# A change to a kernel

A Trainium2 kernel in Tile. Each change is traced through the code before it is run; then its result is given, and at the end why.

## The inputs

From the reference program:

~~~python
D_MODEL = 1024
BATCH = 1
SEQ = 256
DEPTH = 2
RWKV_HEADS = 8
RWKV_HEAD_DIM = 64
RWKV_WIDTH = RWKV_HEADS * RWKV_HEAD_DIM
DECAY_LORA = 64
ICLR_LORA = 64
GATE_LORA = 128
RWKV_GN_EPS = 64e-5
RWKV_COLS = 3 * RWKV_WIDTH + DECAY_LORA + ICLR_LORA + GATE_LORA
RWKV_SPLITS = (RWKV_WIDTH, 2 * RWKV_WIDTH, 3 * RWKV_WIDTH, 3 * RWKV_WIDTH + DECAY_LORA, 3 * RWKV_WIDTH + DECAY_LORA + ICLR_LORA)
NSA_Q_HEADS = 8
NSA_KV_HEADS = 2
NSA_GROUP = NSA_Q_HEADS // NSA_KV_HEADS
NSA_HEAD_DIM = 64
NSA_WIDTH = NSA_Q_HEADS * NSA_HEAD_DIM
CMP_STRIDE = 16
CMP_BLOCK = 2 * CMP_STRIDE
CMP_HIDDEN = 256
SEL_BLOCK = 64
SEL_TOPK = 16
WINDOW = 512
Q_BLOCK = 128
FORCE_SCORE = 1e4
NEG_INF = -1e30
ROPE_THETA = 500000.0
ROPE_DIM = NSA_HEAD_DIM // 4
KV_COLS = 6 * NSA_KV_HEADS * NSA_HEAD_DIM
NSA_GATE_COLS = 3 * NSA_Q_HEADS
MERGE_COLS = 2 * D_MODEL
IN_COLS = RWKV_COLS + NSA_WIDTH + KV_COLS + NSA_GATE_COLS + MERGE_COLS
N_EXPERTS = 16
N_GROUPS = 4
TOP_K = 2
D_EXPERT = 512
~~~

The reference program's inputs, by name, type and shape:

~~~text
x: float32 [1, 256, 1024]
c: float32 [1, 1024]
w_ada: float32 [2, 1024, 6144]
b_ada: float32 [2, 6144]
norm_g: float32 [2, 2, 1024]
w_in: float32 [2, 1024, 5144]
b_in: float32 [2, 5144]
rwkv_mu: float32 [2, 1792]
rwkv_w0: float32 [2, 512]
rwkv_w2: float32 [2, 64, 512]
rwkv_a0: float32 [2, 512]
rwkv_a2: float32 [2, 64, 512]
rwkv_g2: float32 [2, 128, 512]
rwkv_k_k: float32 [2, 512]
rwkv_k_a: float32 [2, 512]
rwkv_r_k: float32 [2, 8, 64]
rwkv_gn_g: float32 [2, 512]
rwkv_gn_b: float32 [2, 512]
qk_norm_g: float32 [2, 4, 64]
cmp_pos: float32 [2, 2, 32, 64]
cmp_w1: float32 [2, 2, 2048, 256]
cmp_w2: float32 [2, 2, 256, 64]
w_up_rwkv: float32 [2, 512, 1024]
w_up_nsa: float32 [2, 512, 1024]
w_out: float32 [2, 1024, 1024]
router_w: float32 [1024, 16]
router_b: float32 [16]
exp_w_gate: float32 [2, 16, 1024, 512]
exp_w_up: float32 [2, 16, 1024, 512]
exp_w_down: float32 [2, 16, 512, 1024]
~~~

## The kernel

This version passes the check below. Parts that the changes do not touch are left out, as marked.

~~~python
import itertools
import math
from contextlib import ExitStack, contextmanager
import numpy as np
import concourse.bass as bass
import concourse.tile as tile
from concourse import mybir
from concourse._compat import with_exitstack
F32 = mybir.dt.float32
F32R = mybir.dt.float32r
I32 = mybir.dt.int32
AF = mybir.ActivationFunctionType
ALU = mybir.AluOpType
AX = mybir.AxisListType
T = 256
D = 1024
L = 2
NK = D // 128
NE = 16
NPAIR = NE // 2
ORDER = (0, 1, 6, 7, 2, 3, 4, 5)
CAP = 64
LATER = 0
PW = (2,)
STEPS = "a p0 p1 a i0 a i1 k c0 a b p2 a i2 c1 h a p3 a i3 c2 a c3 a q z m4 r"
MS, MP, MQ = 0, 0, 0
XB = 4
RA_N, RB_N, RC_N = 3, 5, 6
NEG = -1e30
TINY = float(np.finfo(np.float32).tiny)
DEC = 0.5 * math.exp(-0.5)
GELU_C = math.sqrt(2.0 / math.pi)
MAGIC = float(0x5F3759DF)
V_ADA, V_NG, V_BIN, V_MU, V_W0, V_A0, V_KK, V_KA, V_RK, V_GNG, V_GNB, V_BM, V_C = (
    0, 48, 64, 78, 92, 96, 100, 104, 108, 112, 116, 120, 136)
NV = 144
C_ID, C_B64, C_TRI, C_SM, C_AM, C_CM, C_B8, C_LM = 0, 128, 256, 384, 640, 896, 1024, 1152
C_BM, C_DJ, C_IO, C_RM, C_LOW, C_COS, C_SIN, C_CC, C_CS, C_RI = (
    1536, 1552, 1560, 1816, 2072, 2088, 2104, 2120, 2128, 2136)
C_ST = 2138
NCST = 2170
R_B, R_G = 0, 1304
NR = 1304 + 256
M_WA, M_G2, M_C2, M_CP, M_WG = 0, 512, 1024, 1280, 1312
NM = 1312 + 192
def _rope(pos):
    inv = np.power(np.float32(500000.0), -np.arange(8, dtype=np.float32) * np.float32(2.0) / np.float32(16))
    ang = pos.astype(np.float32)[:, None] * inv[None, :].astype(np.float32)
    return np.cos(ang).astype(np.float32), np.sin(ang).astype(np.float32)
def _constants():
    c = np.zeros((128, NCST), np.float32)
# ... lines 52 to 81 left out
    c[:32, C_CC:C_CC + 8] = np.tile(co, (2, 1))
    c[:32, C_CS:C_CS + 8] = np.tile(si, (2, 1))
    c[:, C_ST:C_ST + 32] = (p % 32)[:, None] == np.arange(32)[None, :]
    c[:, C_RI] = p >= 31
    c[:, C_RI + 1] = 1.0
    return c
@with_exitstack
def tile_trunk(ctx: ExitStack, tc: tile.TileContext, a: dict, layers=L, dump=None):
    nc = tc.nc
    ve, ac, po, pe, sp = nc.vector, nc.scalar, nc.gpsimd, nc.tensor, nc.sync
    dump = dump or (lambda *x: None)
    cst = ctx.enter_context(tc.tile_pool(name="cst", bufs=1))
    ringa = ctx.enter_context(tc.tile_pool(name="ringa", bufs=RA_N, reuse_waits="tile"))
    ringd = ctx.enter_context(tc.tile_pool(name="ringd", bufs=1, reuse_waits="tile"))
    lay = ctx.enter_context(tc.tile_pool(name="lay", bufs=1))
    tn = ctx.enter_context(tc.tile_pool(name="tn", bufs=2))
    phase = {}
    def psum_phase(name, **bufs):
        if phase:
            phase["stack"].close()
        phase["stack"] = ExitStack()
        phase["pool"] = phase["stack"].enter_context(
            tc.tile_pool(name="ps" + name, bufs=2, space=bass.MemoryType.PSUM, reuse_waits="tile"))
        phase["bufs"] = bufs
    def ps(tag):
        return phase["pool"].tile([128, 512], F32, name="ps_" + tag, tag=tag, bufs=phase["bufs"][tag])
    C = cst.tile([128, NCST], F32, name="C")
    ac.dma_start(C[:, 0:128], a["cst"][:, 0:128])
    ident = C[:, C_ID:C_ID + 128]
    ones = cst.tile([128, 128], F32, name="ones")
    ve.memset(ones, 1.0)
    mhalf = cst.tile([128, 1], F32, name="mhalf")
    ve.memset(mhalf, -0.5)
    xT = cst.tile([128, NK, T], F32, name="xT")
    crow = cst.tile([128, D], F32, name="crow")
    rw = cst.tile([128, NK * NE + NE], F32, name="rw")
    @contextmanager
    def later(n):
        tc.cur_priority += n
        yield
        tc.cur_priority -= n
    def load(name, *idx, pool=None):
        w = (pool or ringa).tile([128, 2048], F32, name="w", tag="w")
        src = a[name]
        for i in idx:
            src = src[i]
        sp.dma_start(w, src)
        return w
    def rsqrt_n(x, n, pool, parts=128):
        it = pool.tile([128, n], I32, name="rs_i", tag=f"rs_i{n}")[:parts]
        h = pool.tile([128, n], F32, name="rs_h", tag=f"rs_h{n}")[:parts]
        t = pool.tile([128, n], F32, name="rs_t", tag=f"rs_t{n}")[:parts]
        ve.tensor_scalar(it, x.bitcast(I32), 1, None, op0=ALU.logical_shift_right)
# ... lines 135 to 137 left out
        for i in range(3):
            ve.tensor_mul(t, y, y)
            ve.tensor_mul(t, t, h)
            y2 = pool.tile([128, n], F32, name="rs_y", tag=f"rs_y{n}_{i % 2}")[:parts]
            ve.scalar_tensor_tensor(y2, t, 1.5, y, op0=ALU.add, op1=ALU.mult)
            y = y2
        return y
    def rsqrt(x, n, pool, parts=128):
        if n not in PW:
            return rsqrt_n(x, n, pool, parts)
        y = pool.tile([128, n], F32, name="rs", tag=f"rs{n}")[:parts]
        po.tensor_tensor(y, x, mhalf[:parts].to_broadcast([parts, n]), op=ALU.pow)
        return y
    def bc(ap, shape):
        return ap.to_broadcast(shape)
    def load_vec(l):
        v = lay.tile([128, NV], F32, name="vec", tag="vec", bufs=2)
        ac.dma_start(v, a["vec"][l])
        return v
    def ada_begin(v):
        cs = lay.tile([128, NK], F32, name="cs", tag="cs")
        ac.activation(cs, v[:, V_C:V_C + 8], AF.Tanh, scale=0.5)
        ve.tensor_scalar(cs, cs, 0.5, 0.5, op0=ALU.mult, op1=ALU.add)
        ve.tensor_mul(cs, cs, v[:, V_C:V_C + 8])
        return cs
    def ada_piece(l, ci, mod, v):
        for r in range(2):
            w = load("ada", l, ci, r, pool=ringd).rearrange("p (j k) -> p j k", j=2)
            for j in range(2):
                o = 4 * ci + 2 * r + j
                ve.tensor_tensor_reduce(w[:, j, :], w[:, j, :], crow, 1.0, 0.0, op0=ALU.mult, op1=ALU.add,
                                        accum_out=mod[:, o:o + 1])
        ve.tensor_add(mod[:, ci * 4:ci * 4 + 4], mod[:, ci * 4:ci * 4 + 4], v[:, V_ADA + ci * 4:V_ADA + ci * 4 + 4])
    def sumsq(p, d, sq):
        ac.activation(sq, xT[:, d, :], AF.Square)
        for tt in range(2):
            pe.matmul(p[:, tt * 128:tt * 128 + 128], lhsT=sq[:, tt * 128:tt * 128 + 128], rhs=ones,
                      start=(d == 0 and tt == 0), stop=(d == NK - 1), skip_group_check=True)
    def norm_rs(p):
        ms = tn.tile([128, 2], F32, name="ms", tag="ms")
        ve.tensor_scalar(ms, p[:, 0:256:128], 1.0 / D, 1e-6, op0=ALU.mult, op1=ALU.add)
        return rsqrt(ms, 2, tn)
    def norm_gain(v, which, mod, sc0):
        G = tn.tile([128, NK], F32, name="ng", tag="ng")
        ve.scalar_tensor_tensor(G, mod[:, sc0:sc0 + 8], 1.0, v[:, V_NG + 8 * which:V_NG + 8 * which + 8],
                                op0=ALU.add, op1=ALU.mult)
        return G
    def rs_rows(rs):
        rx = tn.tile([128, 2, 128], F32, name="rx", tag="rx", bufs=1)
        ve.tensor_copy(rx, bc(rs.unsqueeze(2), [128, 2, 128]))
        pr = ps("tr")
        for tt in range(2):
            pe.transpose(pr[:, tt * 128:tt * 128 + 128], rx[:, tt, :], ident)
        r = lay.tile([128, T], F32, name="rsb", tag="rsb")
        ac.activation(r, pr[:, 0:T], AF.Copy)
        return r
    def norm_apply(hT, pr, G, mod, sh0):
        for k in range(NK):
            h = hT[:, k, 0:T]
            ve.scalar_tensor_tensor(h, xT[:, k, :], G[:, k:k + 1], pr[:, 0:T], op0=ALU.mult, op1=ALU.mult)
            ac.activation(h, h, AF.Identity, bias=mod[:, sh0 + k:sh0 + k + 1])
    def split(hi, lo, x):
        ac.activation(hi, x, AF.Copy)
        ve.tensor_sub(lo, x, hi.bitcast(F32))
    def split_w(pool, w):
        wh, wl = [pool.tile([128, NK, 128], F32R, name=f"w2{i}", tag=f"w2{i}") for i in range(2)]
        split(wh, wl, w)
        return wh, wl
    def mm3(out, w2, x2, ks=range(NK)):
        for k in ks:
            for i, j in ((0, 0), (1, 0), (0, 1)):
                pe.matmul(out, lhsT=w2[i][:, k, :], rhs=x2[j][:, k, :], start=(k == ks[0] and not (i or j)),
                          stop=(k == ks[-1] and j == 1), skip_group_check=True)
    persist = {}
    psum_phase("A0", mm=2, tr=2, rw=2, sq=1, rc=1)
    v = load_vec(0)
    sp.dma_start(xT, a["x"])
    cs = ada_begin(v)
    pss = ps("sq")
    for k in range(NK):
        sq = tn.tile([128, T], F32, name="nt1", tag="nt1")
        sumsq(pss, k, sq)
    persist["pr"] = rs_rows(norm_rs(pss))
    mod = lay.tile([128, 48], F32, name="mod", tag="mod", bufs=2)
    with tc.tile_pool(name="start", bufs=8, reuse_waits="tile") as start:
        csx = start.tile([128, NK, 32], F32, name="csx", tag="csx", bufs=1)
        ve.tensor_copy(csx, bc(cs.unsqueeze(2), [128, NK, 32]))
        part = start.tile([128, 1], F32, name="part", tag="part", bufs=1)
        ve.memset(part, 1.0 / 32)
        for ci in range(4):
            p = ps("mm")
            for r in range(2):
                w = load("ada0", ci, r, pool=start)
                for j in range(4):
                    pe.matmul(p[32 * j:32 * j + 32, :], lhsT=csx[:, 4 * r + j], rhs=w[:, 512 * j:512 * j + 512],
                              start=(r == 0), stop=(r == 1), skip_group_check=True)
            rows_ = start.tile([128, 512], F32, name="adar", tag="adar", bufs=2)
            ac.activation(rows_, p, AF.Copy)
            p = ps("tr")
            for j in range(4):
                pe.matmul(p[:, j:j + 1], lhsT=rows_[:, 128 * j:128 * j + 128], rhs=part, start=True, stop=True)
            ve.tensor_add(mod[:, ci * 4:ci * 4 + 4], p[:, 0:4], v[:, V_ADA + ci * 4:V_ADA + ci * 4 + 4])
    persist["mod"], persist["vec"] = mod, v
    sp.dma_start(crow, a["c"].to_broadcast([128, D]))
    with tc.tile_pool(name="silu", bufs=1) as silu:
        t = silu.tile([128, D], F32, name="t")
        ac.activation(t, crow, AF.Tanh, scale=0.5)
        ve.tensor_scalar(t, t, 0.5, 0.5, op0=ALU.mult, op1=ALU.add)
        ve.tensor_mul(crow, crow, t)
    sp.dma_start(C[:, 128:], a["cst"][:, 128:])
    for l in range(layers):
        mod, v = persist["mod"], persist["vec"]
        todo = [(l, ci, mod, v) for ci in range(4, 12)]
        if l + 1 < layers:
            mod2, v2 = lay.tile([128, 48], F32, name="mod", tag="mod", bufs=2), load_vec(l + 1)
            persist["mod"], persist["vec"] = mod2, v2
            todo += [(l + 1, ci, mod2, v2) for ci in range(4)]
        hT = lay.tile([128, NK, T + 1], F32, name="hT", tag="hT")
        norm_apply(hT, persist["pr"], norm_gain(v, 0, mod, 8), mod, 0)
        dump(f"h{l}", hT[:, :, 0:T])
        P = ExitStack()
        wk = P.enter_context(tc.tile_pool(name=f"wk{l}", bufs=1, reuse_waits="tile"))
        row = wk.tile([128, NR], F32, name="row")
        mis = wk.tile([128, NM], F32, name="mis")
# ... lines 262 to 266 left out
        hv = wk.tile([128, 8], F32, name="hv")
        ve.tensor_scalar(hv, v[:, V_W0:V_W0 + 8], 0.5, None, op0=ALU.mult)
        hka = wk.tile([128, 8], F32, name="hka")
        ve.tensor_scalar(hka[:, 0:4], v[:, V_KA:V_KA + 4], 0.5, None, op0=ALU.mult)
        ve.tensor_scalar(hka[:, 4:8], v[:, V_KA:V_KA + 4], -0.5, 1.0, op0=ALU.mult, op1=ALU.add)
        omu = wk.tile([128, 28], F32, name="omu")
        ve.tensor_scalar(omu[:, 0:14], v[:, V_MU:V_MU + 14], -1.0, 1.0, op0=ALU.mult, op1=ALU.add)
        ve.tensor_mul(omu[:, 14:28], omu[:, 0:14], v[:, V_BIN:V_BIN + 14])
        hbm = wk.tile([128, 16], F32, name="hbm")
        ve.tensor_scalar(hbm, v[:, V_BM:V_BM + 16], 0.5, None, op0=ALU.mult)
        yaT = wk.tile([128, 4, T], F32, name="yaT")
        ybT = wk.tile([128, 4, T], F32, name="ybT")
        win = persist.pop("win", {})
        def wcol(ci, l=l, win=win):
            if ci not in win:
                win[ci] = load("win", l, ci).rearrange("p (k n) -> p k n", k=NK)
            return win[ci]
        NA = ExitStack()
        nka = NA.enter_context(tc.tile_pool(name=f"nka{l}", bufs=1, reuse_waits="tile", side="right"))
        RP = ExitStack()
        rk3 = RP.enter_context(tc.tile_pool(name=f"ri{l}", bufs=1, reuse_waits="tile", side="right"))
        rk2 = RP.enter_context(tc.tile_pool(name=f"rk{l}", bufs=1, reuse_waits="tile", side="right"))
        RQ = ExitStack()
        rk1 = RQ.enter_context(tc.tile_pool(name=f"rp{l}", bufs=1, reuse_waits="tile"))
        def rt(shape, name, bufs=1, dt=F32):
            return (rk3 if name in ("Xs", "TT", "Tm", "Al") else rk2).tile([128] + shape, dt, name=name, tag=name, bufs=bufs)
        def rp(shape, name, bufs=1, dt=F32):
            return rk1.tile([128] + shape, dt, name=name, tag=name, bufs=bufs)
        def proj(col, j, out):
            ci, o = col
            w = wcol(ci)
            p = ps("mm")
            for k in range(NK):
                pe.matmul(p[:, 0:T], lhsT=w[:, k, o:o + 128], rhs=hT[:, k, 0:T], start=(k == 0), stop=(k == NK - 1))
            pb = rp([T + 1], "pb", 2)
            po.memset(pb[:, 0:1], 0.0)
            ac.activation(pb[:, 1:T + 1], p[:, 0:T], AF.Identity, bias=v[:, V_BIN + j:V_BIN + j + 1])
            t = rp([T], "pbt")
            ac.activation(t, p[:, 0:T], AF.Identity, scale=omu[:, j:j + 1], bias=omu[:, 14 + j:15 + j])
            ve.scalar_tensor_tensor(out, pb[:, 0:T], v[:, V_MU + j:V_MU + j + 1], t, op0=ALU.mult, op1=ALU.add)
# ... lines 307 to 309 left out
        TL = rp([2, T], "TL")
# ... lines 311 to 317 left out
        ve.tensor_scalar(sgl, sgl, 0.5, 0.5, op0=ALU.mult, op1=ALU.add)
# ... lines 319 to 329 left out
        def prep(p):
# ... lines 331 to 348 left out
            GP = rt([4, 65], "GP", 2)
# ... lines 350 to 375 left out
            BK = rp([4, 128], "BK", 1)
# ... lines 377 to 379 left out
            AR, AT, RB = ARs[p % 2], ATs[p % 2], RBs[p % 2]
# ... lines 381 to 393 left out
            SC = rt([4, 256], "SC", 2)
# ... lines 395 to 407 left out
            UV = rt([4, 128], "UV", 2)
# ... lines 409 to 417 left out
        def inverse(p, AR, AT, RB, SC, UV, bkt, GP, gT, bon):
# ... lines 419 to 428 left out
            AB = rt([8, 4, 8], "AB", 1)
            ac.activation(AB.rearrange("p s c t -> p (s c t)"), pab[:, 0:256], AF.Copy)
            X = rt([4, 8], "X", 2)
# ... lines 432 to 436 left out
            TT = rt([4, 128], "TT", 2)
# ... lines 438 to 444 left out
            for li in range(3):
# ... lines 446 to 456 left out
                if li < 2:
                    Tm, TTn = rt([4, 128], "Tm", 2), rt([4, 128], "TT", 2)
                    ve.tensor_sub(TTn, TT, p24)
                    TT = TTn
# ... lines 461 to 469 left out
        def chain(p, TTd, AR, AT, RB, SC, UV, bkt, GP, gT, bon):
            S = None
            pRY, pUS = ps("sq"), ps("rc")
            pR, pY = pRY[:, 0:256], pRY[:, 256:512]
            for c in range(4):
# ... lines 475 to 501 left out
                if c:
                    pe.matmul(pY[:, c * 64:c * 64 + 64], lhsT=AR[:, c, 128:256], rhs=S, start=False, stop=True,
                              skip_group_check=True)
                if c < 3:
                    S = Sn
            pY4 = pY.rearrange("p (c i) -> p c i", c=4)
            mean = rt([4], "mean")
            ve.tensor_reduce(mean, pY4, axis=AX.X, op=ALU.add)
            ve.tensor_scalar(mean, mean, 1.0 / 64, None, op0=ALU.mult)
            yc = rt([8, 32], "adx", 1).rearrange("p (c x) n -> p c (x n)", c=4)
# ... lines 512 to 514 left out
            var = rt([4], "var")
            ve.tensor_reduce(var, ysq, axis=AX.X, op=ALU.add)
            ve.tensor_scalar(var, var, 1.0 / 64, 64e-5, op0=ALU.mult, op1=ALU.add)
            rstd = rsqrt(var, 4, tn)
# ... lines 519 to 529 left out
            po.tensor_mul(yaT[:, p, :], yt, gT)
        def ada_step():
            if todo:
                ada_piece(*todo.pop(0))
        merged = iter(range(16))
        def merges(n, h2=None):
            for j in itertools.islice(merged, n):
                w = wcol(12 + j // 2)
                p = ps("sq" if h2 and j % 3 == 2 else "mm")
                o = 128 * (j % 2)
                if h2:
                    mm3(p[:, 0:T], split_w(wsp, w[:, :, o:o + 128]), h2)
                else:
                    for k in range(NK):
                        pe.matmul(p[:, 0:T], lhsT=w[:, k, o:o + 128], rhs=hT[:, k, 0:T], start=(k == 0), stop=(k == NK - 1))
                ac.activation(mth[:, j, :], p[:, 0:T], AF.Tanh, scale=0.5, bias=hbm[:, j:j + 1])
        def nt(shape, name, bufs=1, dt=F32, pool=None):
            return (pool or nka).tile([128] + shape, dt, name=name, tag=name, bufs=bufs)
        QK = nt([2, 12, 64], "QK")
        KC = nt([2, 256], "KC")
        VS = nt([2, 2, 128], "VS")
        GT = nt([2, 24], "GT")
        def tok(tt, w, n, p, po_):
            for k in range(NK):
                pe.matmul(p[:, po_:po_ + n], lhsT=hT[:, k, tt * 128:tt * 128 + 128], rhs=w[:, k, 0:n],
                          start=(k == 0), stop=(k == NK - 1), skip_group_check=True)
        def rows2(o, n):
            return row[:, o:o + n].unsqueeze(1).to_broadcast([128, 2, n])
        hh = nt([128], "hh")
        blks = []
        qT = nt([4, T], "qT")
        KCZ = nt([2, 32], "KCZ")
        VC = nt([4, 64], "VC")
        gv = row[:, R_G:R_G + 256].rearrange("p (i d) -> p i d", i=4)
        def rms_rope(x, parts, n, gains, cosv, sinv, name):
            sq = nt([n, 64], name + "sq")[:parts]
            po.tensor_mul(sq, x, x)
# ... lines 567 to 582 left out
        def compressed():
            p = ps("mm")
            for tt in range(2):
                tok(tt, wcol(7), 256, p, 256 * tt)
            ve.tensor_add(KC, p.rearrange("p (a n) -> p a n", a=2), rows2(R_B, 256))
            p = ps("mm")
            for tt in range(2):
                tok(tt, wgt, 24, p, 24 * tt)
            ve.tensor_add(GT, p[:, 0:48].rearrange("p (a n) -> p a n", a=2), rows2(R_B + 1280, 24))
            ac.activation(GT, GT, AF.Tanh, scale=0.5)
            ve.tensor_scalar(GT, GT, 0.5, 0.5, op0=ALU.mult, op1=ALU.add)
# ... lines 594 to 614 left out
                p = ps("mm")
# ... lines 616 to 622 left out
                p = ps("mm")
# ... lines 624 to 631 left out
                ph = ps("mm")
# ... lines 633 to 685 left out
        for step in STEPS.split():
# ... lines 687 to 689 left out
            elif step[0] == "p":
# ... lines 691 to 695 left out
                if n == 3:
                    RQ.close()
                    mg = P.enter_context(tc.tile_pool(name=f"mg{l}", bufs=1, reuse_waits="tile"))
                    mth = mg.tile([128, 16, T], F32, name="mth")
# ... lines 700 to 719 left out
        HS = ExitStack()
        wsp = HS.enter_context(tc.tile_pool(name=f"wsp{l}", bufs=2, reuse_waits="tile"))
        hsp = HS.enter_context(tc.tile_pool(name=f"hsp{l}", bufs=1, reuse_waits="tile"))
        h2 = [hsp.tile([128, NK, T], F32R, name=f"h2{i}") for i in range(2)]
        for k in range(NK):
            split(h2[0][:, k, :], h2[1][:, k, :], hT[:, k, 0:T])
        NP = ExitStack()
        nkb = NP.enter_context(tc.tile_pool(name=f"nkb{l}", bufs=1, reuse_waits="tile", side="right"))
        def nt(shape, name, bufs=1, dt=F32):
            return nkb.tile([128] + shape, dt, name=name, tag=name, bufs=bufs)
        merges(MQ, h2)
        KZ = nt([2, 2, 2, T], "KZ")
# ... lines 732 to 767 left out
        for g in range(2):
            E = []
            for qt in range(2):
                n = 128 * (qt + 1)
                S_ = nt([4, 2, n], f"S{qt}", 2)
# ... lines 773 to 797 left out
            for hp in range(2):
# ... lines 799 to 801 left out
                for i in range(2):
                    r = 2 * hp + i
                    PT = nt([2, 384], "PT", 2)
# ... lines 805 to 831 left out
        E_ = ExitStack()
        ringb = E_.enter_context(tc.tile_pool(name=f"ringb{l}", bufs=RB_N, reuse_waits="tile", side="right"))
        bg = E_.enter_context(tc.tile_pool(name=f"bg{l}", bufs=1, reuse_waits="tile", side="right"))
        U = ExitStack()
        wsp = U.enter_context(tc.tile_pool(name=f"wsu{l}", bufs=2, reuse_waits="tile", side="right"))
        mm_ = U.enter_context(tc.tile_pool(name=f"mm{l}", bufs=1, reuse_waits="tile", side="right"))
        mx_ = P.enter_context(tc.tile_pool(name=f"mx{l}", bufs=1, reuse_waits="tile"))
        y2, m2 = [[p_.tile([128, NK, T], F32R, name=f"{n}2{i}") for i in range(2)] for n, p_ in (("y", mx_), ("m", mm_))]
        gmh = tn.tile([128, NK], F32, name="gmh", tag="gmh")
# ... lines 841 to 844 left out
        loaded = {}
        slots = []
        def fetch(upto):
            while len(loaded) < min(upto, len(chunks)):
                i = len(loaded)
                c = chunks[i]
                loaded[c] = load("exp", l, *c, pool=slots[i % len(slots)])
# ... lines 852 to 854 left out
        for j in range(NK):
            p = ps("mm")
            w2 = [wsp.tile([128, NK, 128], F32R, name=f"w2{i}", tag=f"w2{i}") for i in range(2)]
# ... lines 858 to 861 left out
            m1, m = [mx_.tile([128, T], F32, name=f"m{i}", tag=f"m{i}", bufs=2) for i in range(2)]
# ... lines 863 to 867 left out
        ringc = E_.enter_context(tc.tile_pool(name=f"ringc{l}", bufs=RC_N, reuse_waits="tile"))
        slots += [ringa] * RA_N + [ringd] + [ringc] * RC_N + [ringb] * RB_N
        nring = len(slots)
        fetch(nring)
        G2 = lay.tile([128, NK], F32, name="G2", tag="G2")
        ve.scalar_tensor_tensor(G2, mod[:, 32:40], 1.0, v[:, V_NG + 8:V_NG + 16], op0=ALU.add, op1=ALU.mult)
        rwg = tn.tile([128, NK, NE], F32, name="rwg", tag="rwg", bufs=1)
        ve.tensor_mul(rwg, rw[:, 0:NK * NE].rearrange("p (k e) -> p k e", e=NE), bc(G2.unsqueeze(2), [128, NK, NE]))
        ht = bg.tile([128, 2, D], F32, name="ht", tag="ht")
# ... lines 877 to 880 left out
        ss = tn.tile([128, 2, 4], F32, name="ss", tag="ss")
        for d in range(NK):
            w = wo[d // 2]
            p = ps("mm")
# ... lines 885 to 888 left out
            if d % 2:
# ... lines 890 to 894 left out
                for tt in range(2):
                    ac.activation(tn.tile([128, T], F32, name="nt1", tag="nt1"), p[:, tt * 256:tt * 256 + 256], AF.Square,
# ... lines 897 to 900 left out
        mo = E_.enter_context(tc.tile_pool(name=f"mo{l}", bufs=1, reuse_waits="tile"))
        def mt(shape, name, bufs=1, dt=F32):
            return mo.tile([128] + shape, dt, name=name, tag=name, bufs=bufs)
        gfh = mt([NK], "gfh")
        ve.tensor_scalar(gfh, mod[:, 40:48], 0.5, None, op0=ALU.mult)
        ms = tn.tile([128, 2], F32, name="ms", tag="ms")
        ve.tensor_reduce(ms, ss, axis=AX.X, op=ALU.add)
        ve.tensor_scalar(ms, ms, 1.0 / D, 1e-6, op0=ALU.mult, op1=ALU.add)
        rs = rsqrt(ms, 2, tn)
        hs = mt([512], "hs")
        lg = hs[:, 0:384]
        ve.tensor_copy(lg[0:16, 0:T], pL[0:16, 0:T])
        ve.tensor_copy(lg[0:16, T:384], pL[0:16, T:T + 1].to_broadcast([16, 128]))
        pl = ps("tr")
        for i in range(3):
            pe.transpose(pl[:, 16 * i:16 * i + 16], lg[0:16, 128 * i:128 * i + 128], ident[0:16, 0:16])
        lb = mt([16], "lb")
        ac.activation(lb, pl[:, 32:48], AF.Copy)
        sco = mt([2, 16], "sco")
        for tt in range(2):
            ve.scalar_tensor_tensor(sco[:, tt], pl[:, 16 * tt:16 * tt + 16], rs[:, tt:tt + 1], lb, op0=ALU.mult, op1=ALU.add)
        ac.activation(sco, sco, AF.Tanh, scale=0.5)
        ve.tensor_scalar(sco, sco, 0.5, 0.5, op0=ALU.mult, op1=ALU.add)
        ssc = mt([2, 16], "ssc")
        ve.tensor_add(ssc, sco, rw[:, 128:144].unsqueeze(1).to_broadcast([128, 2, 16]))
        g8 = ssc.rearrange("p a (g i) -> p (a g) i", i=4)
        pr6 = mt([8, 6], "pr6")
        ve.tensor_add(pr6[:, :, 0:3], g8[:, :, 0:3], g8[:, :, 1:4])
        ve.tensor_add(pr6[:, :, 3:5], g8[:, :, 0:2], g8[:, :, 2:4])
        ve.tensor_add(pr6[:, :, 5:6], g8[:, :, 0:1], g8[:, :, 3:4])
        gs = mt([2, 4], "gs")
        ve.tensor_reduce(gs.rearrange("p a g -> p (a g)"), pr6, axis=AX.X, op=ALU.max)
        def ranks(x, m, name):
            xi, xj = x.unsqueeze(3).to_broadcast([128, m, 4, 4]), x.unsqueeze(2).to_broadcast([128, m, 4, 4])
            gt, eq = mt([m, 4, 4], name + "gt"), mt([m, 4, 4], name + "eq")
            ve.tensor_tensor(gt, xj, xi, op=ALU.is_gt)
            ve.tensor_tensor(eq, xj, xi, op=ALU.is_equal)
            low = C[:, C_LOW:C_LOW + 16].rearrange("p (i j) -> p i j", i=4).unsqueeze(1).to_broadcast([128, m, 4, 4])
            ve.tensor_mul(eq, eq, low)
            ve.tensor_add(gt, gt, eq)
            r = mt([m, 4], name + "rk")
            ve.tensor_reduce(r, gt, axis=AX.X, op=ALU.add)
            return r
        gr = ranks(gs, 2, "g")
        ve.tensor_scalar(gr, gr, 0.0, None, op0=ALU.is_equal)
        er = ranks(g8, 8, "e")
        sel = mt([2, 16], "sel")
        s8 = sel.rearrange("p a (g i) -> p (a g) i", i=4)
        ve.tensor_scalar(s8, er, 1.5, None, op0=ALU.is_lt)
        ve.tensor_mul(s8, s8, gr.rearrange("p a g -> p (a g)").unsqueeze(2).to_broadcast([128, 8, 4]))
        wt = mt([2, 16], "wt")
        ve.tensor_mul(wt, sco, sel)
        wsum = mt([2], "wsum")
        ve.tensor_reduce(wsum, wt, axis=AX.X, op=ALU.add)
        ve.reciprocal(wsum, wsum)
        ve.tensor_mul(wt, wt, wsum.unsqueeze(2).to_broadcast([128, 2, 16]))
        hth = mt([2, D], "hth", dt=F32R)
        htl = lay.tile([128, NK, T + 1], F32R, name="htl", tag="hT").rearrange("p k t -> p (k t)")[:, 0:2 * D].rearrange(
            "p (a n) -> p a n", a=2)
        for tt in range(2):
# ... lines 961 to 965 left out
        tri = C[:, C_TRI:C_TRI + 128]
        pe.matmul(pC[:, 0:32], lhsT=tri, rhs=sel.rearrange("p a e -> p (a e)"), start=True, stop=False, skip_group_check=True)
        pe.matmul(pC[:, 16:32], lhsT=ones, rhs=sel[:, 0, :], start=False, stop=True, skip_group_check=True)
        both = mt([16], "both")
        ve.tensor_add(both, sel[:, 0, :], sel[:, 1, :])
        pe.matmul(pC[:, 32:48], lhsT=ones, rhs=both, start=True, stop=True, skip_group_check=True)
        rkp = mt([2, 16], "rkp")
        ve.scalar_tensor_tensor(rkp, pC[:, 0:32].rearrange("p (a e) -> p a e", a=2), 1.0, sel, op0=ALU.add, op1=ALU.mult)
        ve.tensor_scalar(rkp, rkp, -1.0, None, op0=ALU.add)
        cmx = mt([8], "cmx")
        ve.tensor_reduce(cmx, pC[:, 32:48].rearrange("p (q e) -> p q e", e=2), axis=AX.X, op=ALU.max)
        cni = mt([24], "cni", dt=I32)
        ve.tensor_copy(cni[:, 0:16], pC[:, 32:48])
        ve.tensor_copy(cni[:, 16:24], cmx)
        cnt = [nc.values_load(cni[0:1, 16 + q:17 + q], min_val=0, max_val=T) for q in range(NPAIR)]
        psum_phase(f"M{l}", mm=4, tr=2, rw=2)
        OH, OW = mt([2, 256], "OH", dt=F32R), mt([2, 2, 64], "OW")
        ohTs, ohTx = [mt([T], f"ohT{i}", dt=F32R) for i in range(2)], mt([2, T], "ohTx", dt=F32R)
        sws = [mt([1], f"sw{i}") for i in range(3)]
        hsTs = [mt([4, 128], "hsT"), mt([4, 64], "hsTx0"), mt([4, 64], "hsTx1")]
        yh, yl = mt([D], "yh", dt=F32R), mt([D], "yl", dt=F32R)
        xeA = mt([NK, T], "xeA")
        xeB = bg.tile([128, 2, D], F32, name="xeB", tag="ht").rearrange("p a n -> p (a n)").rearrange("p (k t) -> p k t", k=NK)
        xes = [xeA, xeB]
        iota = C[:, C_IO:C_IO + 256]
        def gather(xe):
            for kq in range(4):
                p = ps("rw")
                for k in range(2):
                    kk_ = 2 * kq + k
                    for i, h in enumerate((hth, htl)):
                        for tt in range(2):
                            pe.matmul(p[:, k * 256:k * 256 + 256], lhsT=h[:, tt, kk_ * 128:kk_ * 128 + 128], rhs=OH[:, tt],
                                      start=(i == 0 and tt == 0), stop=(i == 1 and tt == 1), skip_group_check=True)
                for k in range(2):
                    kk_ = 2 * kq + k
                    ac.activation(xe[:, kk_, 0:T], p[:, k * 256:k * 256 + 256], AF.Identity, scale=G2[:, kk_:kk_ + 1],
                                  bias=mod[:, 24 + kk_:25 + kk_])
        def gather4(e0, xe):
            for tt in range(2):
                ve.tensor_tensor(OH[:, tt].rearrange("p (e s) -> p e s", e=4),
                                 iota[:, 0:64].unsqueeze(1).to_broadcast([128, 4, 64]),
                                 rkp[:, tt, e0:e0 + 4].unsqueeze(2).to_broadcast([128, 4, 64]), op=ALU.is_equal)
            gather(xe)
        def places(cols, sw, put):
            for tt in range(2):
                for i, (e, s0) in enumerate(cols):
                    ve.tensor_scalar(OW[:, tt, i], iota[:, s0:s0 + 64], rkp[:, tt, e:e + 1], wt[:, tt, e:e + 1],
                                     op0=ALU.is_equal, op1=ALU.mult)
            pw = ps("tr")
            for tt in range(2):
                pe.transpose(pw[:, tt * 128:tt * 128 + 128], OW[:, tt].rearrange("p e s -> p (e s)"), ident)
            ve.tensor_reduce(sw, pw[:, 0:T], axis=AX.X, op=ALU.add)
            for out, sl in put:
                ve.tensor_scalar(out, pw[sl, 0:T], 0.0, None, op0=ALU.is_gt)
        def gated(p_g, p_u, sw, parts):
            h = hs[0:parts]
            ac.activation(h, p_g, AF.Tanh, scale=0.5)
            ve.scalar_tensor_tensor(h, h, 1.0, p_g, op0=ALU.add, op1=ALU.mult)
            ve.scalar_tensor_tensor(h, p_u, sw[0:parts], h, op0=ALU.mult, op1=ALU.mult)
            p = ps("tr")
            for f in range(4):
                pe.transpose(p[:, f * parts:f * parts + parts], h[:, f * 128:f * 128 + 128], ident[0:parts, 0:parts])
            hsT = hsTs[parts == 64]
            ac.activation(hsT.rearrange("p f s -> p (f s)"), p[:, 0:4 * parts], AF.Copy)
            return hsT
        def split_y(p, o):
            split(yh[:, o:o + 512], yl[:, o:o + 512], p)
        def scatter(cols, pss=None):
            for dj in range(0, NK, 2):
                p = ps("rw")
                for i in range(2):
                    o, ohT = cols[dj + i]
                    for j, y in enumerate((yh, yl)):
                        pe.matmul(p[:, i * 256:i * 256 + 256], lhsT=y[:, o:o + 128], rhs=ohT, start=(j == 0), stop=(j == 1),
                                  skip_group_check=True)
                for i in range(2):
                    d = dj + i
                    ve.scalar_tensor_tensor(xT[:, d, :], p[:, i * 256:i * 256 + 256], gfh[:, d:d + 1], xT[:, d, :],
                                            op0=ALU.mult, op1=ALU.add)
                    if pss is not None:
                        sumsq(pss, d, tn.tile([128, T], F32, name="nt1", tag="nt1"))
        def hidden(i):
            e0, xe = 2 * ORDER[i], xes[(i // 2) % 2]
            pg, pu = ps("mm"), ps("mm")
            for m, p in ((0, pg), (1, pu)):
                for k in range(NK):
                    for e in range(2):
                        w = loaded[e0 + e, m, k // 4].rearrange("p (k n) -> p k n", k=4)
                        o = 128 * (i % 2) + 64 * e
                        pe.matmul(p[64 * e:64 * e + 64, :], lhsT=xe[:, k, o:o + 64], rhs=w[:, k % 4, :],
                                  start=(k == 0), stop=(k == NK - 1), skip_group_check=True)
            return gated(pg, pu, sws[i % 2], 128)
        def down(i, hsT):
            e0 = 2 * ORDER[i]
            p2 = [ps("mm"), ps("mm")]
            for f in range(4):
                for n in range(2):
                    for e in range(2):
                        w = loaded[e0 + e, 2, f // 2].rearrange("p (k n) -> p k n", k=2)
                        pe.matmul(p2[n][64 * e:64 * e + 64, :], lhsT=hsT[:, f, 64 * e:64 * e + 64],
                                  rhs=w[:, f % 2, n * 512:n * 512 + 512], start=(f == 0), stop=(f == 3), skip_group_check=True)
            for n in range(2):
                split_y(p2[n], 512 * n)
        def extra(i, xe, again=False):
            for e in (2 * ORDER[i], 2 * ORDER[i] + 1):
                n = nc.values_load(cni[0:1, e:e + 1], min_val=0, max_val=T)
                with tc.If(n > CAP):
                    wl = {(m, r): load("exp", l, e, m, r, pool=ringb if m or r else ringc) if again else
                          loaded[e, m, r] for m in range(3) for r in range(2)}
                    for tt in range(2):
                        ve.tensor_scalar(OH[:, tt], iota, rkp[:, tt, e:e + 1], None, op0=ALU.is_equal)
                    gather(xe)
                    def block(b):
                        po.memset(ohTx.bitcast(F32), 0.0)
                        lo, hi = slice(0, 64), slice(64, 128)
                        places(((e, 64 * b), (e, 64 * b)), sws[2], ((ohTx[lo, 0], lo), (ohTx[hi, 1], hi)))
                        p = ps("mm")
                        for k in range(NK):
                            for m in range(2):
                                w = wl[m, k // 4].rearrange("p (k n) -> p k n", k=4)
                                pe.matmul(p[64 * m:64 * m + 64, :], lhsT=xe[:, k, 64 * b:64 * b + 64], rhs=w[:, k % 4, :],
                                          start=(k == 0), stop=(k == NK - 1), skip_group_check=True)
                        hsT = gated(p[0:64], p[64:128], sws[2], 64)
                        p = ps("mm")
                        for f in range(4):
                            w = wl[2, f // 2].rearrange("p (k n) -> p k n", k=2)
                            for m in range(2):
                                pe.matmul(p[64 * m:64 * m + 64, :], lhsT=hsT[:, f, :], rhs=w[:, f % 2, 512 * m:512 * m + 512],
                                          start=(f == 0), stop=(f == 3), skip_group_check=True)
                        split_y(p, 0)
                        scatter([(128 * (d % 4), ohTx[:, d // 4]) for d in range(NK)])
                    block(1)
                    with tc.If(n > 2 * CAP):
                        block(2)
                        block(3)
        def prepare(i):
            q = ORDER[i]
            places(((2 * q, 0), (2 * q + 1, 0)), sws[i % 2], ((ohTs[i % 2], slice(0, 128)),))
        gather4(2 * ORDER[0], xes[0])
        prepare(0)
        for i in range(NPAIR):
            last = i == NPAIR - 1
            other = xes[1 - (i // 2) % 2]
            hsT = hidden(i)
            fetch(12 * i + nring + 8 * (i == 0))
            if last and l + 1 < layers:
                persist["win"] = {ci: load("win", l + 1, ci).rearrange("p (k n) -> p k n", k=NK) for ci in range(RA_N)}
            if i:
                with tc.If(cnt[ORDER[i]] > CAP):
                    extra(i, other)
            if last:
                with tc.If(cnt[ORDER[0]] > CAP):
                    extra(0, other, again=True)
            fetch(12 * i + 8 + nring)
            down(i, hsT)
            fetch(12 * i + 12 + nring)
            if not last:
                if i % 2:
                    gather4(2 * ORDER[i + 1], other)
                prepare(i + 1)
            cols = [(128 * d, ohTs[i % 2]) for d in range(NK)]
            if last and l + 1 < layers:
                pss = ps("mm")
                scatter(cols, pss)
                persist["pr"] = rs_rows(norm_rs(pss))
            else:
                scatter(cols)
        E_.close()
        if l + 1 < layers:
            psum_phase(f"A{l + 1}", mm=2, tr=2, rw=2, sq=1, rc=1)
        dump(f"xo{l}", xT)
    sp.dma_start(a["out"], xT)
    phase["stack"].close()
def _layout(inp):
# ... lines 1141 to 1143 left out
    def col(v, n):
        return v.reshape(n, 128).T
    vec, rows, mis, win, cmpw, up, out = [], [], [], [], [], [], []
    for l in range(L):
# ... lines 1148 to 1161 left out
        win.append(np.concatenate(cols, axis=1).reshape(NK, 128, 20, 256).transpose(2, 1, 0, 3).reshape(20, 128, 2048))
# ... lines 1163 to 1184 left out
def kernel(**inputs):
# ... lines 1186 to 1189 left out
    a = {k[3:]: nc.dram_tensor(k, v.shape, mybir.dt.from_np(v.dtype), kind="ExternalInput").ap() for k, v in arrays.items()}
    w_out = a.pop("out")
    a["wout"] = w_out
    a["out"] = nc.dram_tensor("y", (128, NK, T), F32, kind="ExternalOutput").ap()
# ... lines 1194 to 1199 left out
~~~

## The check

Each version is built for the chip and then run in the instruction-level simulator with its race detector on. The run must end, and the outputs must be finite and agree with the reference within bounds. A version can fail by a data race, a semaphore race, a deadlock, NaN or inf, wrong values, a read of memory that it has not written, or a refusal by the build. The simulator fills memory that was never written with NaN and refuses most reads of bytes that still belong to an earlier tile. Tile gives a tile its slot at its first write; tiles of one tag take their slots in the order in which the code first writes them, while other ready work may be reordered; a deadlock over slots is found when the kernel is built.

## Change 1, to the kernel above

~~~diff
--- before.py
+++ after.py
@@ -25,7 +25,7 @@
 STEPS = "a p0 p1 a i0 a i1 k c0 a b p2 a i2 c1 h a p3 a i3 c2 a c3 a q z m4 r"
 MS, MP, MQ = 0, 0, 0
 XB = 4
-RA_N, RB_N, RC_N = 3, 5, 6
+RA_N, RB_N, RC_N = 3, 5, 7
 NEG = -1e30
 TINY = float(np.finfo(np.float32).tiny)
 DEC = 0.5 * math.exp(-0.5)
@@ -113,7 +113,6 @@
     mhalf = cst.tile([128, 1], F32, name="mhalf")
     ve.memset(mhalf, -0.5)
     xT = cst.tile([128, NK, T], F32, name="xT")
-    crow = cst.tile([128, D], F32, name="crow")
     rw = cst.tile([128, NK * NE + NE], F32, name="rw")
     @contextmanager
     def later(n):
@@ -160,7 +159,7 @@
         ve.tensor_scalar(cs, cs, 0.5, 0.5, op0=ALU.mult, op1=ALU.add)
         ve.tensor_mul(cs, cs, v[:, V_C:V_C + 8])
         return cs
-    def ada_piece(l, ci, mod, v):
+    def ada_piece(l, ci, mod, v, crow):
         for r in range(2):
             w = load("ada", l, ci, r, pool=ringd).rearrange("p (j k) -> p j k", j=2)
             for j in range(2):
@@ -238,15 +237,17 @@
                 pe.matmul(p[:, j:j + 1], lhsT=rows_[:, 128 * j:128 * j + 128], rhs=part, start=True, stop=True)
             ve.tensor_add(mod[:, ci * 4:ci * 4 + 4], p[:, 0:4], v[:, V_ADA + ci * 4:V_ADA + ci * 4 + 4])
     persist["mod"], persist["vec"] = mod, v
-    sp.dma_start(crow, a["c"].to_broadcast([128, D]))
-    with tc.tile_pool(name="silu", bufs=1) as silu:
-        t = silu.tile([128, D], F32, name="t")
+    def load_crow():
+        crow = lay.tile([128, D], F32, name="crow", tag="crow")
+        sp.dma_start(crow, a["c"].to_broadcast([128, D]))
+        t = ringd.tile([128, 2048], F32, name="w", tag="w")[:, 0:D]
         ac.activation(t, crow, AF.Tanh, scale=0.5)
-        ve.tensor_scalar(t, t, 0.5, 0.5, op0=ALU.mult, op1=ALU.add)
-        ve.tensor_mul(crow, crow, t)
-    sp.dma_start(C[:, 128:], a["cst"][:, 128:])
+        po.tensor_scalar(t, t, 0.5, 0.5, op0=ALU.mult, op1=ALU.add)
+        po.tensor_mul(crow, crow, t)
+        return crow
     for l in range(layers):
         mod, v = persist["mod"], persist["vec"]
+        crow = load_crow()
         todo = [(l, ci, mod, v) for ci in range(4, 12)]
         if l + 1 < layers:
             mod2, v2 = lay.tile([128, 48], F32, name="mod", tag="mod", bufs=2), load_vec(l + 1)
@@ -530,7 +531,7 @@
             po.tensor_mul(yaT[:, p, :], yt, gT)
         def ada_step():
             if todo:
-                ada_piece(*todo.pop(0))
+                ada_piece(*todo.pop(0), crow)
         merged = iter(range(16))
         def merges(n, h2=None):
             for j in itertools.islice(merged, n):
@@ -930,9 +931,12 @@
         ve.tensor_add(pr6[:, :, 5:6], g8[:, :, 0:1], g8[:, :, 3:4])
         gs = mt([2, 4], "gs")
         ve.tensor_reduce(gs.rearrange("p a g -> p (a g)"), pr6, axis=AX.X, op=ALU.max)
+        hsTs = [mt([4, 128], "hsT"), mt([4, 64], "hsTx0"), mt([4, 64], "hsTx1")]
+        scr = hsTs[0].rearrange("p f s -> p (f s)")
         def ranks(x, m, name):
             xi, xj = x.unsqueeze(3).to_broadcast([128, m, 4, 4]), x.unsqueeze(2).to_broadcast([128, m, 4, 4])
-            gt, eq = mt([m, 4, 4], name + "gt"), mt([m, 4, 4], name + "eq")
+            o = 32 * (m - 2)
+            gt, eq = [scr[:, o + i * 16 * m:o + (i + 1) * 16 * m].rearrange("p (m i j) -> p m i j", m=m, i=4) for i in range(2)]
             ve.tensor_tensor(gt, xj, xi, op=ALU.is_gt)
             ve.tensor_tensor(eq, xj, xi, op=ALU.is_equal)
             low = C[:, C_LOW:C_LOW + 16].rearrange("p (i j) -> p i j", i=4).unsqueeze(1).to_broadcast([128, m, 4, 4])
@@ -982,8 +986,7 @@
         OH, OW = mt([2, 256], "OH", dt=F32R), mt([2, 2, 64], "OW")
         ohTs, ohTx = [mt([T], f"ohT{i}", dt=F32R) for i in range(2)], mt([2, T], "ohTx", dt=F32R)
         sws = [mt([1], f"sw{i}") for i in range(3)]
-        hsTs = [mt([4, 128], "hsT"), mt([4, 64], "hsTx0"), mt([4, 64], "hsTx1")]
-        yh, yl = mt([D], "yh", dt=F32R), mt([D], "yl", dt=F32R)
+        yh, yl = lay.tile([128, D], F32R, name="yh", tag="crow"), mt([D], "yl", dt=F32R)
         xeA = mt([NK, T], "xeA")
         xeB = bg.tile([128, 2, D], F32, name="xeB", tag="ht").rearrange("p a n -> p (a n)").rearrange("p (k t) -> p k t", k=NK)
         xes = [xeA, xeB]
@@ -1015,10 +1018,11 @@
             pw = ps("tr")
             for tt in range(2):
                 pe.transpose(pw[:, tt * 128:tt * 128 + 128], OW[:, tt].rearrange("p e s -> p (e s)"), ident)
-            ve.tensor_reduce(sw, pw[:, 0:T], axis=AX.X, op=ALU.add)
+            if sw is not None:
+                ve.tensor_reduce(sw, pw[:, 0:T], axis=AX.X, op=ALU.add)
             for out, sl in put:
                 ve.tensor_scalar(out, pw[sl, 0:T], 0.0, None, op0=ALU.is_gt)
-        def gated(p_g, p_u, sw, parts):
+        def gated(p_g, p_u, sw, parts, hsT):
             h = hs[0:parts]
             ac.activation(h, p_g, AF.Tanh, scale=0.5)
             ve.scalar_tensor_tensor(h, h, 1.0, p_g, op0=ALU.add, op1=ALU.mult)
@@ -1026,9 +1030,7 @@
             p = ps("tr")
             for f in range(4):
                 pe.transpose(p[:, f * parts:f * parts + parts], h[:, f * 128:f * 128 + 128], ident[0:parts, 0:parts])
-            hsT = hsTs[parts == 64]
             ac.activation(hsT.rearrange("p f s -> p (f s)"), p[:, 0:4 * parts], AF.Copy)
-            return hsT
         def split_y(p, o):
             split(yh[:, o:o + 512], yl[:, o:o + 512], p)
         def scatter(cols, pss=None):
@@ -1055,7 +1057,8 @@
                         o = 128 * (i % 2) + 64 * e
                         pe.matmul(p[64 * e:64 * e + 64, :], lhsT=xe[:, k, o:o + 64], rhs=w[:, k % 4, :],
                                   start=(k == 0), stop=(k == NK - 1), skip_group_check=True)
-            return gated(pg, pu, sws[i % 2], 128)
+            gated(pg, pu, sws[i % 2], 128, hsTs[0])
+            return hsTs[0]
         def down(i, hsT):
             e0 = 2 * ORDER[i]
             p2 = [ps("mm"), ps("mm")]
@@ -1067,38 +1070,46 @@
                                   rhs=w[:, f % 2, n * 512:n * 512 + 512], start=(f == 0), stop=(f == 3), skip_group_check=True)
             for n in range(2):
                 split_y(p2[n], 512 * n)
-        def extra(i, xe, again=False):
-            for e in (2 * ORDER[i], 2 * ORDER[i] + 1):
-                n = nc.values_load(cni[0:1, e:e + 1], min_val=0, max_val=T)
-                with tc.If(n > CAP):
-                    wl = {(m, r): load("exp", l, e, m, r, pool=ringb if m or r else ringc) if again else
-                          loaded[e, m, r] for m in range(3) for r in range(2)}
-                    for tt in range(2):
-                        ve.tensor_scalar(OH[:, tt], iota, rkp[:, tt, e:e + 1], None, op0=ALU.is_equal)
-                    gather(xe)
-                    def block(b):
-                        po.memset(ohTx.bitcast(F32), 0.0)
-                        lo, hi = slice(0, 64), slice(64, 128)
-                        places(((e, 64 * b), (e, 64 * b)), sws[2], ((ohTx[lo, 0], lo), (ohTx[hi, 1], hi)))
-                        p = ps("mm")
-                        for k in range(NK):
-                            for m in range(2):
-                                w = wl[m, k // 4].rearrange("p (k n) -> p k n", k=4)
-                                pe.matmul(p[64 * m:64 * m + 64, :], lhsT=xe[:, k, 64 * b:64 * b + 64], rhs=w[:, k % 4, :],
-                                          start=(k == 0), stop=(k == NK - 1), skip_group_check=True)
-                        hsT = gated(p[0:64], p[64:128], sws[2], 64)
-                        p = ps("mm")
-                        for f in range(4):
-                            w = wl[2, f // 2].rearrange("p (k n) -> p k n", k=2)
-                            for m in range(2):
-                                pe.matmul(p[64 * m:64 * m + 64, :], lhsT=hsT[:, f, :], rhs=w[:, f % 2, 512 * m:512 * m + 512],
-                                          start=(f == 0), stop=(f == 3), skip_group_check=True)
-                        split_y(p, 0)
-                        scatter([(128 * (d % 4), ohTx[:, d // 4]) for d in range(NK)])
-                    block(1)
-                    with tc.If(n > 2 * CAP):
-                        block(2)
-                        block(3)
+        lo, hi = slice(0, 64), slice(64, 128)
+        def block_hidden(e, b, wl, xe, hsT):
+            places(((e, 64 * b), (e, 64 * b)), sws[2], ())
+            p = ps("mm")
+            for k in range(NK):
+                for m in range(2):
+                    w = wl[m, k // 4].rearrange("p (k n) -> p k n", k=4)
+                    pe.matmul(p[64 * m:64 * m + 64, :], lhsT=xe[:, k, 64 * b:64 * b + 64], rhs=w[:, k % 4, :],
+                              start=(k == 0), stop=(k == NK - 1), skip_group_check=True)
+            gated(p[0:64], p[64:128], sws[2], 64, hsT)
+        def block_down(e, b, wl, hsT):
+            po.memset(ohTx.bitcast(F32), 0.0)
+            places(((e, 64 * b), (e, 64 * b)), None, ((ohTx[lo, 0], lo), (ohTx[hi, 1], hi)))
+            p = ps("mm")
+            for f in range(4):
+                w = wl[2, f // 2].rearrange("p (k n) -> p k n", k=2)
+                for m in range(2):
+                    pe.matmul(p[64 * m:64 * m + 64, :], lhsT=hsT[:, f, :], rhs=w[:, f % 2, 512 * m:512 * m + 512],
+                              start=(f == 0), stop=(f == 3), skip_group_check=True)
+            split_y(p, 0)
+            scatter([(128 * (d % 4), ohTx[:, d // 4]) for d in range(NK)])
+        def extra(i, xe, part, again=False):
+            with tc.If(cnt[ORDER[i]] > CAP):
+                for j in range(2):
+                    e = 2 * ORDER[i] + j
+                    n = nc.values_load(cni[0:1, e:e + 1], min_val=0, max_val=T)
+                    with tc.If(n > CAP):
+                        wl = {(m, r): load("exp", l, e, m, r, pool=ringc) if again else loaded[e, m, r]
+                              for m in range(3) for r in range(2)}
+                        if part == 0 or again:
+                            for tt in range(2):
+                                ve.tensor_scalar(OH[:, tt], iota, rkp[:, tt, e:e + 1], None, op0=ALU.is_equal)
+                            gather(xe)
+                            with tc.If(n > 2 * CAP):
+                                for b in (2, 3):
+                                    block_hidden(e, b, wl, xe, hsTs[1 + j])
+                                    block_down(e, b, wl, hsTs[1 + j])
+                            block_hidden(e, 1, wl, xe, hsTs[1 + j])
+                        if part == 1 or again:
+                            block_down(e, 1, wl, hsTs[1 + j])
         def prepare(i):
             q = ORDER[i]
             places(((2 * q, 0), (2 * q + 1, 0)), sws[i % 2], ((ohTs[i % 2], slice(0, 128)),))
@@ -1112,12 +1123,11 @@
             if last and l + 1 < layers:
                 persist["win"] = {ci: load("win", l + 1, ci).rearrange("p (k n) -> p k n", k=NK) for ci in range(RA_N)}
             if i:
-                with tc.If(cnt[ORDER[i]] > CAP):
-                    extra(i, other)
+                extra(i, other, 0)
+                fetch(12 * i + 8 + nring)
+                extra(i, other, 1)
             if last:
-                with tc.If(cnt[ORDER[0]] > CAP):
-                    extra(0, other, again=True)
-            fetch(12 * i + 8 + nring)
+                extra(0, other, 0, again=True)
             down(i, hsT)
             fetch(12 * i + 12 + nring)
             if not last:
~~~

### Trace

1. Hunks in order.
- `RC_N` 6 to 7: one more 8192-byte slot in `ringc`, so `nring` is 16.
- `crow` leaves `cst`.
- `ada_piece` takes `crow`.
- The start block: the old `crow` load, the `silu` pool and `sp.dma_start(C[:, 128:], a["cst"][:, 128:])` go. `load_crow` comes, with tag `crow` in `lay` and scratch in `ringd`.
- The loop calls `load_crow()`; `ada_step` passes it on.
- `hsTs` is made earlier, and `ranks` uses `hsTs[0]` as scratch.
- `yh` takes tag `crow` in `lay`.
- `places` accepts `sw=None`; `gated` takes `hsT`.
- `extra` is split into `block_hidden` and `block_down`, with parts 0 and 1.
- The expert loop puts a `fetch` between the parts.

2. Space. `ringc` adds 8192 bytes. `yh` leaves `mo` (4096 saved), and four rank tiles go: 2·128 + 2·512 = 1280 bytes. Net growth in the expert phase is 2816 bytes; the `crow` slot only moves between pools. The total cannot be formed, because lines with tiles are left out.

3. Tag `crow`, one slot. The order of first writes is crow(0), yh(0), crow(1), yh(1). Can crow(0) still be needed when yh(0) is written? `crow` is read only by `ada_piece`, through `ada_step`. `STEPS` holds nine `a`, and `todo` has twelve entries in layer 0; the other calls are in unseen lines. The printed expert section, from the creation of `yh` on, has no `ada_step`. For crow(1), the DMA waits for the last `scatter` of layer 0 to read `yh`, which depends on nothing that the DMA feeds. No cycle shows.

4. The `ringd` scratch in `load_crow`. In layer 0 it is the first `ringd` tile. In layer 1 the slot last held a chunk with i % 16 = 3, that is 83, offset 11 of pair 6, consumed by layer 0's expert loop. `ac.activation(t, crow, ...)` writes `t[:, 0:1024]` before `po.tensor_scalar` reads it; both operands are SBUF, which GpSimd may access. Tile orders the engines. Closed.

5. The ranks scratch. For m = 2: o = 0, `gt` is 0:32 and `eq` 32:64. For m = 8: o = 192, `gt` is 192:320 and `eq` 320:448, inside 512. The values are reduced into `r` before `gated` writes `hsTs[0]`. The ranges of the two calls are disjoint. Closed.

6. The ring with 16 slots: `ringa` 0–2, `ringd` 3, `ringc` 4–10, `ringb` 11–15. First trip, i = 0: `fetch(24)` after `hidden(0)` reuses chunks 0–7, all read by `hidden(0)` if the gate and up chunks come first (the chunk list is unseen). The old second fetch, 0 + 8 + 16 = 24, would add nothing there. Middle trip, i = 3: `fetch(52)`, then `extra(3, other, 0)`, then `fetch(60)`, which replaces chunks up to 43, the eight gate and up chunks of pair 3. `extra(3, other, 1)` reaches only `wl[2, ...]`, offsets 8–11. Last trip, i = 7: everything up to 96 is already loaded. `extra(0, other, 0, again=True)` loads six tiles per expert into `ringc`, which holds 84–90; those were read by `hidden(7)` and `extra(7, other, 0)`, both earlier. `down(7)` reads 92–95, slots 12–15 in `ringb`. The reload does not wait on `down(7)`. Closed.

7. The split `extra`. Does `hsTs[1 + j]` live from part 0 to part 1? Blocks 2 and 3 are complete before `block_hidden(e, 1, ...)` writes it, and each j has its own tile. Both parts run under the same two conditions, `cnt[ORDER[i]] > CAP` and `n > CAP`, so a taken part 1 had a taken part 0. `places(..., None, ...)` rewrites only `OW` and `ohTx`, and `ohTx` is cleared first by the `memset`. `sws[2]` is written by `block_hidden`'s `places` before `gated` reads it. Is `yh` clobbered? `block_down` ends with its own `scatter` before `down(i, hsT)` refills `yh`. Closed.

8. The removed DMA. Which lines write `C`? Before the change there were two printed: `ac.dma_start(C[:, 0:128], a["cst"][:, 0:128])` for the identity, and `sp.dma_start(C[:, 128:], a["cst"][:, 128:])` just ahead of the layer loop. The second is a minus line, and no plus line writes any part of `C`. `load_crow` writes only `crow` and `t`. After the change columns 128 to 2169 of `C` have no printed writer.

9. Could another line write them? Lines 262 to 266 are left out, next to the creation of `row` and `mis`, and the diff does not change them. A load there would have made the removed one redundant; nothing printed points to that.

10. Who reads those columns? `tri = C[:, C_TRI:C_TRI + 128]` is columns 256:384, the stationary operand of `pe.matmul(pC[:, 0:32], ...)`. `low` in `ranks` is 2056:2072, an operand of `ve.tensor_mul(eq, eq, low)`. `iota` is 1560:1816, compared in `gather4` and `places`. Every one runs unconditionally in layer 0. The other constants (`C_B64`, `C_SM`, `C_AM`, the rope tables) belong to the RWKV and attention parts, whose lines are mostly left out, so a still earlier read is likely. `C` is a `cst` tile with `bufs=1`, held by the kernel from the start, so the bytes are its own and were never written; the simulator has them as NaN.

11. Does ordering help? No: Tile makes waits from accesses, and with no write to those columns there is nothing to wait for. The read meets unwritten bytes on every schedule.

12. Weighing. The crow/yh sharing, the scratch and the sixteen-slot ring hold by the printed lines; nothing there predicts a deadlock, and space grows by 2816 bytes against an unknown margin. The lost load of `C[:, 128:]` is certain on the printed lines and is met in the first layer. NaN would follow from it, but the first event is the read of memory that was never written. The forecast is a failure of that kind, with NaN as its nearest alternative name.

Verdict before the run: it reads memory that it has not written, or goes out of bounds (chance of passing: 5 in 100).

### Result

The version read memory that it had not written, or went out of bounds.

~~~text
RuntimeError: Attempt to read data for sbuf tensor C_70 (id: 6) accessed memory that's uninitialized
~~~

## Trying a fix

Step 8 found this fault: the message's tensor `C_70` is the `cst` tile `C`, uninitialized in columns 128 to 2169 once the second DMA is gone. The repair must supply that one load; ahead of the layer loop it serves every reader.

~~~diff
--- before.py
+++ after.py
@@ -246,4 +246,5 @@
         po.tensor_mul(crow, crow, t)
         return crow
+    sp.dma_start(C[:, 128:], a["cst"][:, 128:])
     for l in range(layers):
         mod, v = persist["mod"], persist["vec"]
~~~

The two DMAs together write all 2170 columns of `C`, and Tile makes each reader wait for its columns. The load takes no new slot or byte, and the failing version already passed the build, so space and slots held. The load now precedes both `crow` loads on the same queue, which adds no dependency. A second fault in the shared `crow` slot or the split `extra` could still show, but steps 3 and 7 speak against it. Chance of passing: 89 in 100.

The patched version passed the check.

The pass confirms that the missing load was the fault, and no second one showed in the simulator; the patched version was not run on a chip. The patch cures it: the readers of `C[:, 128:]` have a written source again. It gives up no part of the change beyond putting back one deleted line, and no printed line needs the same mend. No run tested the ring, `crow` or `extra` hunks alone.

## Why change 1 failed

The rule comes from the message and the check: a version can fail by a read of memory that it has not written. Tile makes waits from accesses, so without a write a reader has nothing to wait for. Before the change, the load just ahead of the layer loop gave the mask, triangle and index constants their producer.

On a chip (not run) the mask, triangle and index constants would be whatever SBUF held, so the results would be wrong. By the code, then, a chip would be harmed as well.

The trace in hindsight. Step 8 decided it, by looking for any remaining writer of `C`; step 10 confirmed unconditional readers.

Step 10 has a false range: "`low` in `ranks` is 2056:2072". `C_LOW` is 2072, so it is 2072:2088; the columns are still unwritten.

Step 3 is false in "`crow` is read only by `ada_piece`": `load_crow` also reads it, in `ac.activation(t, crow, ...)` and `po.tensor_mul(crow, crow, t)`. Step 7 is false in "rewrites only `OW` and `ohTx`": `places` also fills the PSUM tile `pw`.

Steps 3, 6 and 9 rested on left-out lines: the other calls of `ada_step`, the chunk list, and 262 to 266. The result settles step 9 as far as it matters: no hidden load had filled the columns of `C` at which the run stopped. The build of the patched version settles space. Its run bears on the ring only for the simulator and the data used, and the text does not show which `tc.If` bodies were taken.

To carry over. When a change removes or rewrites a setup block, list each statement deleted with it and find, for every tile it wrote, another writer of the same columns before their first read.
